# A change to a kernel

A Trainium2 kernel in raw Bass. Each change is traced through the code before it is run; then its result is given, and at the end why.

## The inputs

From the reference program:

~~~python
D_MODEL = 1024
BATCH = 1
SEQ = 512
DEPTH = 2
GRID_W = 64
CTX_LEN = 256
HEAD_DIM = 64
ATT_HEADS = (D_MODEL // 2) // HEAD_DIM
ATT_KV_HEADS = ATT_HEADS // 4
ATT_GROUP = ATT_HEADS // ATT_KV_HEADS
ATT_WIDTH = ATT_HEADS * HEAD_DIM
KV_WIDTH = ATT_KV_HEADS * HEAD_DIM
WINDOW = 128
BLOCK = 128
ROPE_BASE = 10000.0
RWKV_HEADS = (D_MODEL // 2) // HEAD_DIM
RWKV_WIDTH = RWKV_HEADS * HEAD_DIM
DECAY_LORA = 64
ICLR_LORA = 64
GATE_LORA = 128
MLP_HIDDEN = 4 * D_MODEL
N_EVEN = (DEPTH + 1) // 2
N_ODD = DEPTH // 2
NORM_EPS = 1e-6
GN_EPS = 64e-5
ATT_SPLITS = (ATT_WIDTH, KV_WIDTH, KV_WIDTH)
RWKV_SPLITS = (RWKV_WIDTH, RWKV_WIDTH, RWKV_WIDTH, DECAY_LORA, DECAY_LORA, ICLR_LORA, ICLR_LORA, GATE_LORA)
ATT_IN_WIDTH = ATT_WIDTH + 2 * KV_WIDTH
RWKV_IN_WIDTH = 3 * RWKV_WIDTH + 2 * DECAY_LORA + 2 * ICLR_LORA + GATE_LORA
AB_IN_WIDTH = ATT_IN_WIDTH + RWKV_IN_WIDTH
MIX_WIDTH = ATT_WIDTH + RWKV_WIDTH
F32 = jnp.float32
_drawn_inputs = setup_inputs
def setup_inputs(seed: int = 0) -> dict:
    key = jax.random.key(seed)
    ks = jax.random.split(key, 26)
    D = D_MODEL
    def nrm(k, shape, s):
        return jax.random.normal(k, shape, F32) * s
    return {
        'x': nrm(ks[0], (BATCH, SEQ, D), 1.0),
        'c': nrm(ks[1], (BATCH, D), 1.0),
        'ctx': nrm(ks[2], (BATCH, CTX_LEN, D), 1.0),
        'c_ctx': nrm(ks[3], (D,), 1.0),
        'mod_w': nrm(ks[4], (DEPTH, D, 6 * D), 0.5 * D ** -0.5),
        'mod_b': nrm(ks[5], (DEPTH, 6 * D), 0.02),
        'norm_g': 1.0 + nrm(ks[6], (DEPTH, 4, D), 0.02),
        'mlp_w1': nrm(ks[7], (DEPTH, D, MLP_HIDDEN), D ** -0.5),
        'mlp_w2': nrm(ks[8], (DEPTH, MLP_HIDDEN, D), MLP_HIDDEN ** -0.5),
        'ab_w_in': nrm(ks[9], (N_EVEN, D, AB_IN_WIDTH), D ** -0.5),
        'ab_w_out': nrm(ks[10], (N_EVEN, MIX_WIDTH, D), MIX_WIDTH ** -0.5),
        'att_sink': nrm(ks[11], (N_EVEN, ATT_HEADS), 0.5),
        'rwkv_mu': jax.random.uniform(ks[12], (N_EVEN, RWKV_IN_WIDTH), F32, 0.0, 1.0),
        'rwkv_w0': nrm(ks[13], (N_EVEN, 2, RWKV_WIDTH), 0.5),
        'rwkv_w2': nrm(ks[14], (N_EVEN, 2, DECAY_LORA, RWKV_WIDTH), 0.5 * DECAY_LORA ** -0.5),
        'rwkv_a0': nrm(ks[15], (N_EVEN, 2, RWKV_WIDTH), 0.5),
        'rwkv_a2': nrm(ks[16], (N_EVEN, 2, ICLR_LORA, RWKV_WIDTH), 0.5 * ICLR_LORA ** -0.5),
        'rwkv_g2': nrm(ks[17], (N_EVEN, GATE_LORA, RWKV_WIDTH), GATE_LORA ** -0.5),
        'rwkv_kk': 0.85 + nrm(ks[18], (N_EVEN, RWKV_WIDTH), 0.05),
        'rwkv_ka': 1.0 + nrm(ks[19], (N_EVEN, RWKV_WIDTH), 0.05),
        'rwkv_rk': nrm(ks[20], (N_EVEN, RWKV_HEADS, HEAD_DIM), 0.1),
        'rwkv_ln_w': 1.0 + nrm(ks[21], (N_EVEN, RWKV_WIDTH), 0.02),
        'rwkv_ln_b': nrm(ks[22], (N_EVEN, RWKV_WIDTH), 0.02),
        'conv_w_in': nrm(ks[23], (N_ODD, D, 3 * D), D ** -0.5),
        'conv_w': nrm(ks[24], (N_ODD, 3, D), 3.0 ** -0.5),
        'conv_w_out': nrm(ks[25], (N_ODD, D, D), D ** -0.5),
    }
def setup_inputs(seed=0):
    import zlib
    import numpy as np
    out = dict(_drawn_inputs(seed))
    spreads = {}
    factors = {'norm_g': 2.715,
     'att_sink': 64.0,
     'rwkv_w2': 2.894,
     'rwkv_kk': 61.21,
     'rwkv_ka': 2.758,
     'rwkv_ln_w': 38.814,
     'rwkv_ln_b': 34.924}
    for name, (base, spread) in spreads.items():
        noise = np.random.default_rng([zlib.crc32(name.encode()), seed]).standard_normal(out[name].shape)
        drawn = base * np.exp(spread * noise) if base else spread * noise
        out[name] = __import__('jax').numpy.asarray(drawn.astype(out[name].dtype))
    for name, factor in factors.items():
        out[name] = (out[name] * factor).astype(out[name].dtype)
    return out
~~~

## The kernel

This version passes the check below. Parts that the changes do not touch are left out, as marked.

~~~python
_PRM = [("modb0", 48), ("modb1", 48), ("g00", 8), ("g01", 8), ("g02", 8), ("g03", 8), ("g10", 8), ("g11", 8),
        ("g12", 8), ("g13", 8), ("mu", 15), ("w0", 8), ("a0", 8), ("kk", 4), ("ka", 4), ("rk", 4), ("lnw", 4),
        ("lnb", 4), ("cw", 24), ("sink", 8), ("c", 16)]
_CST = [("ident", 128), ("ones", 128), ("onesh", 128), ("scan", 768), ("upper", 64), ("upper_eq", 64), ("lower", 64),
        ("lvl1", 64), ("lvl1t", 64), ("eye64", 64), ("lvl", 5 * 64)]
_CSA = [("rot", 128), ("sel", 512), ("cos", 512), ("sin", 512), ("band_lo", 128), ("band_hi", 128)]
def _columns(table):
    at, out = 0, {}
    for name, n in table:
        out[name] = (at, n)
        at += n
    return out, at
# ... lines 13 to 39 left out
def build(nc, A):
# ... lines 41 to 45 left out
    MUL, ADD, SUB, MAX, MIN = ALU.mult, ALU.add, ALU.subtract, ALU.max, ALU.min
    P = 128
    T = A["x"].shape[2]
    C = A["ctx"].shape[2]
# ... lines 50 to 56 left out
    Q = 64
    G = 2 * N // P
    GD = N // P
# ... lines 60 to 71 left out
    def sb(stack, name, shape, dt=F32):
        return stack.enter_context(nc.sbuf_tensor(own(name), shape, dt))
    def sems(stack, *names):
        return [stack.enter_context(nc.semaphore(own(n))) for n in names]
# ... lines 76 to 92 left out
    psum = [top.enter_context(nc.psum_tensor(f"bank{i}", [P, 1024], F32)) for i in range(4)]
    def bank(i, lo=0, hi=512):
        return psum[i // 2][:, (i % 2) * 512 + lo:(i % 2) * 512 + hi]
# ... lines 96 to 120 left out
    def keep_warm(n, out, width=512):
        for _ in range(n):
            nc.tensor.matmul(out[:, 0:width], K("ones"), cst[:, 0:width], start=True, stop=True)
# ... lines 124 to 131 left out
    def act_hi(act, n, W, up=0):
# ... lines 133 to 135 left out
        nc.scalar.activation(W[0][n % 2][:], raw[n % 2][:], ACT.Copy).then_inc(hi_ready[n % 2], 1)
# ... lines 137 to 177 left out
    both = ((lambda s, m: 2 * (2 * s + m), (C, N)), (lambda s, m: 2 * (2 * s + m) + 1, (0, C)))
    with ExitStack() as st:
# ... lines 180 to 183 left out
        S = sems(st, "const_in", "x_in", "csig", "cs_ready", "eps_ready", "mod_ready", "sq_ready", "sq_used",
                 "ssum_done", "root_ready", "row_copied", "col_done", "hf_ready", "hs_ready", "hhi_ready", "h_even",
                 "h_odd", "dve_chain")
# ... lines 187 to 190 left out
        with nc.Block() as block:
# ... lines 192 to 202 left out
            def _(act):
# ... lines 204 to 219 left out
                for i in range(S_IN // 2):
                    for s in range(2):
                        act.wait_ge(mod_used[s], i + 1)
                    nc.scalar.activation(rows[:, 512 * i:512 * (i + 1)], bank(4 + i)[0:2], ACT.Copy)\
                        .then_inc(row_copied, 1)
                act.wait_ge(mod_ready, 1)
                for k in range(KT):
# ... lines 227 to 233 left out
                    if odd:
                        i.then_inc(hs_ready, 1)
                        act.wait_ge(hs_ready, k // 2 + 1)
                        i = nc.scalar.activation(hT[0][:, k], hf[k % 4], ACT.Copy)
# ... lines 238 to 240 left out
            def _(pe):
                def modulation(n):
                    pe.wait_ge(raw_loaded[n % 2], 16 * (n // 2 + 1))
                    at = (n % 2) * 256
                    for k in range(KT):
                        last = nc.tensor.matmul(bank(4 + n // 2, at, at + 256)[0:2], cs[:, k, :], raw[n % 2][:, k, :],
# ... lines 247 to 264 left out
                keep_warm(6, bank(6))
# ... lines 266 to 268 left out
            def _(dve):
# ... lines 270 to 279 left out
                link(nc.vector.tensor_tensor(mod0[:], bank(1, 0, 32).rearrange("p (m c) -> p m c", c=2),
                                             R("modb0", 0, 16).unsqueeze(2).to_broadcast([P, 16, 2]), ADD))
                dve.sem_inc(mod_ready, 1)
                for c in range(2):
                    link(nc.vector.scalar_tensor_tensor(nsc[:, c, :], mod0[:, 8:16, c], 1.0, R("g00"), ADD, MUL))
# ... lines 285 to 292 left out
                for k in range(0, KT, 2):
# ... lines 294 to 297 left out
                    for c, lo, hi in streams:
                        i = nc.vector.scalar_tensor_tensor(hT[1][:, k, lo:hi], hf[k % 4][:, lo:hi],
                                                           mod0[:, k, c:c + 1], hT[0][:, k, lo:hi].bitcast(F32), ADD,
# ... lines 301 to 311 left out
    with ExitStack() as st:
# ... lines 313 to 315 left out
        S = sems(st, "later_in", "mus_ready", "pad_ready", "pad_used", "mixed", "dve_chain")
# ... lines 317 to 321 left out
        def acc(n, m, lo, hi):
            t = psum[2 * (n % 2) + m]
            return t[:, 512 + lo:512 + hi] if lo < C else t[:, lo - C:hi - C]
        with clear_then_block(S) as block:
# ... lines 326 to 352 left out
            def _(act):
                for n in range(S_IN, S_MOD):
                    for m in range(2):
# ... lines 356 to 362 left out
                        if t < 6:
                            for lo, hi in segs:
                                i = nc.scalar.activation(d[:, lo - first:hi - first], acc(n, m, lo, hi), ACT.Copy)
                        else:
# ... lines 367 to 371 left out
                            for lo, hi in segs:
                                o = 1 + 2 * (lo > 0)
                                i = nc.scalar.activation(pad[j % 2][:, o + lo:o + hi], acc(n, m, lo, hi), ACT.Copy)
                            i.then_inc(pad_ready, 1)
                            for lo, hi in segs:
                                i = nc.scalar.activation(d[:, lo - first:hi - first], acc(n, m, lo, hi), ACT.Copy,
# ... lines 378 to 385 left out
            def _(dve):
# ... lines 387 to 390 left out
                link(nc.vector.tensor_scalar(mus[:, 0, :], R("mu"), -1.0, 1.0, MUL, ADD))
                dve.sem_inc(mus_ready, 1)
                for j in range(15):
# ... lines 394 to 400 left out
                    link(nc.vector.tensor_tensor(nb[:, a:N + 2], pad[j % 2][:, a:N + 2],
                                                 pad[j % 2][:, a + 2:N + 4], ADD))
                    dve.sem_inc(pad_used, 1)
                    dve.wait_ge(tile_free[n % 2][m], nth(n))
                    for lo, hi in segs:
                        o = 2 * (lo > 0)
                        i = nc.vector.scalar_tensor_tensor(d[:, lo - first:hi - first], nb[:, o + lo:o + hi],
                                                           mus[:, 1, j:j + 1], d[:, lo - first:hi - first], MUL, ADD)
# ... lines 409 to 412 left out
    with ExitStack() as st:
        sq = [sb(st, f"ksq{i}", [P, N]) for i in range(2)]
        S = sems(st, "ksq_ready", "knorm_sum", "knorm_used", "vt_done", "dve_chain")
        ksq_ready, knorm_sum, knorm_used, vt_done, dve_chain = S
        with clear_then_block(S) as block:
            @block.tensor
            def _(pe):
                for g in range(GD):
                    last = nc.tensor.transpose(psum[3][:, g * P:(g + 1) * P], kvT[:, 1, g * P:(g + 1) * P], K("ident"))
                last.then_inc(vt_done, 1)
                for p in range(PAIRS):
# ... lines 424 to 426 left out
                    for lo, hi in ((0, 512), (512, N)):
                        last = nc.tensor.matmul(psum[1 + p % 2][:, lo:hi], K("onesh"), sq[p % 2][:, lo:hi],
# ... lines 429 to 431 left out
            def _(act):
                for p in range(PAIRS):
                    act.wait_ge(knorm_sum, p + 1)
                    nc.scalar.activation(nrm[:, p, :], psum[1 + p % 2][:, 0:N], ACT.Sqrt).then_inc(knorm_used, 1)
                act.wait_ge(vt_done, 1)
                nc.scalar.activation(vtok[:].rearrange("p g c -> p (g c)"), psum[3][:, 0:N], ACT.Copy)
# ... lines 438 to 450 left out
    with ExitStack() as st:
# ... lines 452 to 461 left out
        S = sems(st, "sel_ready", "kd_done", "q_done", "kd_ready", "q_ready", "vs_ready", "s_done", "banded",
                 "max_ready", "exp_ready", "pt_done", "pt_ready", "o_done", "o_ready", "ot_done", "inv_ready",
             "dve_chain")
# ... lines 465 to 467 left out
        NU = len(units)
        SLICE = PAIRS * N // (2 * NU)
# ... lines 470 to 478 left out
        with nc.Fori(0, 2) as kv:
            with clear_then_block(S) as block:
                @block.scalar
                def _(act):
                    nc.scalar.activation(selS[:].rearrange("p a c -> p (a c)"),
                                         csa[:, bass.ds(csa_at["sel"][0] + kv * 256, 256)], ACT.Copy)\
                        .then_inc(sel_ready, 1)
                    nc.scalar.activation(vS[:], vtok[:, :, bass.ds(kv * HD, HD)], ACT.Copy).then_inc(vs_ready, 1)
                    act.wait_ge(kd_done, 1)
                    nc.scalar.activation(kd[:, 0:C], psum[0][:, 0:C], ACT.Copy).then_inc(sel_ready, 1)
                    def exponentials(u):
# ... lines 490 to 496 left out
                        nc.scalar.activation(pr[u % 2][:, 0:width(u)], psum[u % 2][:, 0:width(u)], ACT.Exp,
# ... lines 498 to 501 left out
                    def transposed(u):
# ... lines 503 to 506 left out
                        i = nc.scalar.activation(pt[u % 2][:, 0:min(n, 4) * P], bank(4 + u % 2, 0, min(n, 4) * P),
                                                 ACT.Copy)
                        if n == 5:
                            i = nc.scalar.activation(pt[u % 2][:, 4 * P:5 * P], transposed_at(u, 4), ACT.Copy)
# ... lines 511 to 517 left out
                def _(pool):
                    for u in range(NU):
                        pool.wait_ge(inv_ready, u + 1)
                        at = bass.ds(kv * (NU * SLICE) + u * SLICE, SLICE)
                        nc.gpsimd.tensor_tensor(kk_flat[:, at], kk_flat[:, at], nrm_flat[:, at], MUL)
                @block.tensor
                def _(pe):
                    pe.wait_ge(sel_ready, 1)
                    for lo, hi in ((0, C), (C, 512), (512, N)):
                        nc.tensor.matmul(psum[0][:, lo:hi], selS[:, 0, :], kvT[:, 0, lo:hi], start=True, stop=True)
                    for a, lo, hi in ((0, C, 512), (256, 512, N)):
                        last = nc.tensor.matmul(psum[1][:, a:a + hi - lo], selS[:, 1, :], kvT[:, 0, lo:hi],
# ... lines 530 to 535 left out
                    keep_warm(6, bank(6))
                    def scores(u):
                        i, b, h = units[u]
                        r = slice(h * HD, (h + 1) * HD)
# ... lines 540 to 543 left out
                        t = psum[u % 2]
                        nc.tensor.matmul(t[:, 0:C], lhs, kd[r, 0:C], start=True, stop=True)
                        at = C + js[0] * P
                        n0 = min(len(js) * P, 512 - C)
                        last = nc.tensor.matmul(t[:, C:C + n0], lhs, kd[r, at:at + n0], start=True, stop=True)
                        if len(js) == 3:
                            last = nc.tensor.matmul(t[:, 512:512 + P], lhs, kd[r, at + n0:at + n0 + P], start=True,
# ... lines 551 to 566 left out
                    keep_warm(4, bank(6))
                    for u in range(NU):
                        if u in (1, 2):
                            keep_warm(2, bank(7))
# ... lines 571 to 595 left out
                def _(dve):
# ... lines 597 to 603 left out
                    nc.vector.tensor_tensor(tmp[0][:], psum[0][:, C:N], KA("cos"), MUL)
                    link(nc.vector.tensor_tensor(tmp[1][:], psum[1][:, 0:T], KA("sin"), MUL))
                    link(nc.vector.tensor_tensor(kd[:, C:N], tmp[0][:], tmp[1][:], ADD))
                    dve.sem_inc(kd_ready, 1)
                    for i in range(2):
# ... lines 609 to 611 left out
                        link(nc.vector.tensor_tensor(qs[i][:], tmp[0][:], tmp[1][:], ADD))
                        dve.sem_inc(q_ready, 1)
                    bands = [1]
                    def maximum(u):
                        i, b, h = units[u]
                        e, t = u % 4, psum[u % 2]
                        dve.wait_ge(s_done, u + 1)
                        for c, j in enumerate(keys(b)):
                            if j != b:
                                a = C + c * P
                                nc.vector.tensor_tensor(t[:, a:a + P], t[:, a:a + P],
                                                        KA("band_lo" if j < b else "band_hi"), ADD)\
# ... lines 624 to 626 left out
                        link(nc.vector.reduce_max(mx[:, e:e + 1], t[:, 0:width(u)], AX.X))
# ... lines 628 to 630 left out
                    def denominator(u):
                        e = u % 4
                        dve.wait_ge(exp_ready, 2 * u + 2)
                        link(nc.vector.tensor_tensor(den[:, e:e + 1], rs[:, e:e + 1], es[:, e:e + 1], ADD))
# ... lines 635 to 657 left out
    ND = N // Q
    TURNS = (S_OUT - S_MOD) // PAIRS // 2
    WARM = 192
    LVL = 5
# ... lines 662 to 672 left out
    with nc.Fori(0, PAIRS) as p:
        with ExitStack() as st:
# ... lines 675 to 682 left out
            with clear_then_block(S) as block:
                @block.tensor
                def _(pe):
                    pe.wait_ge(lw_in, 1)
                    for kind in range(2):
                        for d in range(2):
                            r = slice(d * HD, (d + 1) * HD)
                            for lo, hi in ((0, 512), (512, N)):
                                last = nc.tensor.matmul(psum[2 * kind + d][:, lo:hi], lws[r, kind, :],
# ... lines 692 to 695 left out
                    keep_warm(5, bank(7))
                    pe.wait_ge(bsum_in, 1)
                    nc.tensor.matmul(bank(0), K("onesh"), bb[:, 0, 0:T], start=True, stop=True).then_inc(bsum_done, 1)
                    keep_warm(2, bank(7))
                @block.scalar
                def _(act):
                    nc.scalar.activation(lws[:], lw[:, p], ACT.Copy).then_inc(lw_in, 1)
                    for kind, (dst, bias) in enumerate(((sg, "w0"), (al, "a0"))):
                        for d in range(2):
                            act.wait_ge(lora_done, 2 * kind + d + 1)
                            nc.scalar.activation(dst[:, d, :], psum[2 * kind + d][:, 0:N], ACT.Sigmoid,
# ... lines 707 to 711 left out
                    nc.scalar.activation(rS[:], rT[:, p, :], ACT.Copy)
                    nc.scalar.activation(kkS[:], kkT[:, p, :], ACT.Copy).then_inc(own_ready, 1)
                    act.wait_ge(exc_ready, 1)
                    nc.scalar.activation(Pv[:], sg[:], ACT.Exp, scale=-DECAY).then_inc(exp_ready, 1)
                    nc.scalar.activation(vs[:, 0, :], vT[:, p, :], ACT.Copy).then_inc(vs_ready, 1)
                    act.wait_ge(vs_ready, 1)
                    nc.scalar.activation(vs[:, 1, 0:C], vs[:, 0, 0:C][:, ::-1], ACT.Copy)
                    nc.scalar.activation(vs[:, 1, C:N], vs[:, 0, C:N][:, ::-1], ACT.Copy).then_inc(vs_ready, 1)
# ... lines 720 to 728 left out
                def _(dve):
                    link = Chain(dve, dve_chain)
                    dve.wait_ge(sig_ready, 2)
                    nc.vector.tensor_tensor_scan(cum[:, 0, :], K("scan"), sg[:, 0, :], 0.0, MUL, ADD)
                    nc.vector.tensor_tensor_scan(cum[:, 1, :][:, ::-1], K("scan"), sg[:, 1, :][:, ::-1], 0.0, MUL,
                                                 ADD).then_inc(cum_ready, 1)
                    ka = prm[:, bass.ds(prm_at["ka"][0] + p, 1)]
                    link(nc.vector.tensor_scalar(oka[:], ka, -1.0, 1.0, MUL, ADD))
                    dve.wait_ge(sig_ready, 4)
                    link(nc.vector.tensor_scalar(kp[:], al[:], ka, oka[:], MUL, ADD))
# ... lines 739 to 758 left out
                    link(nc.vector.tensor_tensor(bb[:, 1, 0:T], kp[:, 0, C:N], kp[:, 1, C:N], ADD))
# ... lines 760 to 771 left out
        with ExitStack() as st:
            att_, btt, ktt, vtt = (sb(st, n, [P, G, P]) for n in ("at_tok", "b_tok", "k_tok", "v_tok"))
            LT, X, XT, W1, MT = (sb(st, n, [P, 2 * G, Q]) for n in ("LT", "X", "XT", "W1", "MT"))
# ... lines 775 to 777 left out
            F, E, GP, U = LT, X, MT, W1
            S = sems(st, "t_done", "t_ready", "pk_done", "lt_done", "l_done", "rb_done", "pk_used", "lt_used",
                     "l_used", "rb_used", "x0_ready", "x0t_done", "xt0_ready", "x_ready", "xt_ready", "tr_done",
                     "w_done", "w_ready", "xx_done", "me_done", "me_ready", "fg_done", "fg_ready",
                     "u_done", "u_ready", "zp_done", "z_ready", "y_done", "dve_chain", "mprod_ready",
                     "mod_done")
            (t_done, t_ready, pk_done, lt_done, l_done, rb_done, pk_used, lt_used, l_used, rb_used, x0_ready, x0t_done,
             xt0_ready, x_ready, xt_ready, tr_done, w_done, w_ready,
             xx_done, me_done, me_ready, fg_done, fg_ready, u_done, u_ready, zp_done, z_ready, y_done, dve_chain,
             mprod_ready, mod_done) = S
            msum = [t[:].rearrange("p d n -> p (d n)") for t in (kt, vs)]
            NBT = 3
            def half(i):
                return slice(i * Q, (i + 1) * Q)
# ... lines 792 to 802 left out
            def cols(i, b):
                return bank(i).rearrange("p (k j) -> p k j", j=Q)
# ... lines 805 to 808 left out
            def by_head(t, k0, k1):
                return t[:, k0:k1, :].rearrange("p (g h) j -> p h g j", h=2)
            with clear_then_block(S) as block:
# ... lines 812 to 819 left out
                def _(pe):
                    def transposes(src, b, out):
                        for g in range(4 * b, 4 * b + 4):
                            at = (g - 4 * b) * P
                            i = nc.tensor.transpose(out[:, at:at + P],
                                                    src[:, 2 * g:2 * g + 2, :].rearrange("p k j -> p (k j)"),
                                                    K("ident"))
                        return i
                    def first_transposes(b):
                        pe.wait_ge(x0_ready, b + 1)
                        if b:
                            pe.wait_ge(xt0_ready, b)
                        transposes(X, b, bank(5)).then_inc(x0t_done, 1)
                    for b in range(NBT):
# ... lines 834 to 840 left out
                                       kt[:, g // GD, (g % GD) * P:(g % GD + 1) * P],
                                       vs[:, g // GD, (g % GD) * P:(g % GD + 1) * P])[i]
                                last = nc.tensor.transpose(bank(i, (g - 4 * b) * P, (g - 4 * b + 1) * P), src,
                                                           K("ident"))
                        last.then_inc(t_done, 1)
                        if b:
                            pe.wait_ge(pk_used, b)
                        for g, h, c in units(b):
                            at = 512 * h + (g - 4 * b) * P
                            w = 2 if is_lat(g) else 1
                            t0 = (g % GD) * P + c * Q
                            last = nc.tensor.matmul(psum[3][half(c), at:at + w * Q], kt[half(h), g // GD, t0:t0 + Q],
                                                    AR[half(h), g, 0:w, half(c)], start=True, stop=True)
                        last.then_inc(pk_done, 1)
                        if b:
                            pe.wait_ge(lt_used, b)
                        keep_warm(1, bank(4), WARM)
                        for g, c, h in by_rows(b):
                            t0, at = (g % GD) * P + c * Q, (2 * (g - 4 * b) + c) * Q
                            last = nc.tensor.matmul(bank(4, at, at + Q)[half(h)], bt[half(h), g // GD, t0:t0 + Q],
                                                    AR[half(h), g, 0, half(c)], start=True, stop=True)
                        last.then_inc(lt_done, 1)
                        pe.wait_ge(t_ready, b + 1)
                        keep_warm(1, bank(2), WARM)
                        for g, c, h in by_rows(b):
                            if is_lat(g):
                                t0, at = (g % GD) * P + c * Q, (g - 4 * b) * Q
                                last = nc.tensor.matmul(bank(2 + h, at, at + Q)[half(c)],
                                                        bt[half(h), g // GD, t0:t0 + Q], AR[half(h), g, 1, half(c)],
                                                        start=True, stop=True)
                        last.then_inc(rb_done, 1)
                        for g, c, h in by_rows(b):
                            t0, at = (g % GD) * P + c * Q, (2 * (g - 4 * b) + c) * Q
                            last = nc.tensor.matmul(bank(0, at, at + Q)[half(h)], AR[half(h), g, 0, half(c)],
                                                    bt[half(h), g // GD, t0:t0 + Q], start=True, stop=True)
                        last.then_inc(l_done, 1)
                        if b:
                            first_transposes(b - 1)
                        keep_warm(1, bank(1))
# ... lines 880 to 888 stand in the diff
                                pe.wait_ge(x_ready, NBT * (lv - 1) + b + 1)
                            else:
                                pe.wait_ge(*((l_used, NBT), (rb_used, NBT), (xt0_ready, NBT))[b])
                                if b:
                                    keep_warm(2, bank(2 * b))
                            for g, c, h in by_rows(b):
                                n, at = 2 * g + c, (g - 4 * b) * Q
# ... lines 896 to 919 stand in the diff
                        for g, h, c in units(b):
                            k = 2 * g + h
                            nc.tensor.matmul(bank(2 * b, (k - 8 * b) * Q, (k - 8 * b + 1) * Q)[half(c)],
                                             MT[half(c), k, :], vtt[half(c), g, h * Q:(h + 1) * Q], start=True,
                                             stop=True)
                        keep_warm(1, bank(2 * b + 1), WARM)
                        for g, h, c in units(b):
                            k, n = 2 * g + h, 2 * g + c
                            last = nc.tensor.matmul(by_chunk(n, b)[half(h)],
                                                    att_[half(c), g, h * Q:(h + 1) * Q], XT[half(c), k, :],
                                                    start=True, stop=True)
                        last.then_inc(me_done, 1)
                    for b in range(NBT):
                        pe.wait_ge(me_ready, b + 1)
                        keep_warm(1, bank(2 * b), 256)
                        for g, h, c in units(b):
                            k = 2 * g + h
                            nc.tensor.matmul(bank(2 * b, (k - 8 * b) * Q, (k - 8 * b + 1) * Q)[half(c)],
                                             XT[half(c), k, :], F[half(c), k, :], start=True, stop=True)
                        if b == 0:
                            pe.wait_ge(me_ready, NBT)
                        if b == 2:
                            pe.wait_ge(fg_ready, 1)
                        keep_warm(1, bank(2 * b + 1), WARM)
                        for g, h, c in units(b):
                            n = 2 * g + c
                            last = nc.tensor.matmul(by_chunk(n, b)[half(h)],
                                                    ktt[half(c), g, h * Q:(h + 1) * Q],
                                                    vtt[half(c), g, h * Q:(h + 1) * Q], start=True, stop=True)
                        last.then_inc(fg_done, 1)
                    pe.wait_ge(fg_ready, NBT - 1)
                    keep_warm(2, bank(2))
                    pe.wait_ge(fg_ready, NBT)
                    def state_out(s):
                        for d in range(2):
                            n, at = ND * d + s, (s - C // Q) * Q
                            for h in range(2):
                                nc.tensor.matmul(bank(2 + d, at, at + Q)[half(h)], Z[half(h), d, s, :],
                                                 AR[half(h), n // 2, 1, half(n % 2)], start=True, stop=True)
                    def own_out(s):
                        for d in range(2):
                            n = ND * d + s
                            g, c = n // 2, n % 2
                            at = (4 * d + (s - C // Q) // 2) * Q
                            for h in range(2):
                                o = bank(4 + c, at, at + Q)[half(h)]
                                nc.tensor.matmul(o, U[half(c), 2 * g + h, :], RBT[half(c), lat(2 * g + h), :],
                                                 start=True, stop=False)
                                last = nc.tensor.matmul(o, vtt[half(c), g, h * Q:(h + 1) * Q],
                                                        RKT[half(c), lat(2 * g + h), :], start=False, stop=True)
                        return last
                    for s in range(ND):
                        pe.wait_ge(z_ready, s + 1)
                        for d in range(2):
                            n = ND * d + s
                            for h in range(2):
                                at = (2 * (s % 2) + d) * Q
                                last = nc.tensor.matmul(bank(6 + h, at, at + Q)[half(n % 2)], E[half(h), n, :],
                                                        Z[half(h), d, s, :], start=True, stop=True)
                        last.then_inc(u_done, 1)
                        keep_warm(1, bank((s + 1) % 2), 256)
                        if s >= C // Q:
                            state_out(s)
                        pe.wait_ge(u_ready, s + 1)
                        for d in range(2):
                            n = ND * d + s
                            g, c = n // 2, n % 2
                            for h in range(2):
                                last = nc.tensor.matmul(bank(s % 2, d * Q, (d + 1) * Q)[half(h)],
                                                        btt[half(c), g, h * Q:(h + 1) * Q], U[half(c), 2 * g + h, :],
                                                        start=True, stop=True)
                        last.then_inc(zp_done, 1)
                        keep_warm(1, bank((s + 1) % 2), 256)
                        if s >= C // Q:
                            last = own_out(s)
                    last.then_inc(y_done, 1)
                    for s in range(2):
                        pe.wait_ge(mod_used[s], TURNS * p + (S_IN // 2 + TURNS))
                    pe.wait_ge(z_ready, ND + 1)
                    for t in range(TURNS):
                        for s in range(2):
                            for m in range(2):
                                at = 4 * t + 2 * s + m
                                last = nc.tensor.matmul(bank(0, at, at + 1),
                                                        msum[s][:, 256 * t + m * P:256 * t + (m + 1) * P],
                                                        K("ones", 0, 1), start=True, stop=True)
                    last.then_inc(mod_done, 1)
                    keep_warm(4, bank(1))
                @block.scalar
                def _(act):
                    def first_xt(b):
                        act.wait_ge(x0t_done, b + 1)
                        nc.scalar.activation(XT[:, 8 * b:8 * b + 8, :], cols(5, b), ACT.Copy).then_inc(xt0_ready, 1)
                    for b in range(NBT):
                        act.wait_ge(t_done, b + 1)
                        for i, dst in enumerate((att_, btt, ktt, vtt)):
                            j = nc.scalar.activation(dst[:, 4 * b:4 * b + 4, :],
                                                     bank(i).rearrange("p (g c) -> p g c", c=P), ACT.Copy)
                        j.then_inc(t_ready, 1)
# ... lines 1019 to 1029 stand in the diff
                        for c in range(2):
                            i = nc.scalar.activation(of_chunks(E, b)[:, :, c, :],
                                                     chunk_bank(b, c).rearrange("p (g j) -> p g j", j=Q), ACT.Copy)
                        i.then_inc(me_ready, 1)
                @block.gpsimd
                def _(pool):
                    pool.wait_ge(pk_done, NBT)
                    with pool.Fori(0, TURNS) as t:
                        for s in range(2):
                            n = S_MOD + s
                            r = raw[n % 2]
                            pool.wait_ge(raw_loaded[n % 2], 16 * TURNS * p + 16 * t + 16 * (n // 2 + 1))
                            nc.gpsimd.tensor_tensor(r[:], r[:], cs[:, :, 0].unsqueeze(2).to_broadcast([P, KT, 256]),
                                                    MUL).then_inc(mprod_ready, 1)
                            for i, w in enumerate((4, 2)):
                                pool.wait_ge(mprod_ready, 6 * t + (3 * s + i + 1))
                                nc.gpsimd.tensor_tensor(r[:, 0:w, :], r[:, 0:w, :], r[:, w:2 * w, :], ADD)\
                                    .then_inc(mprod_ready, 1)
                            pool.wait_ge(mprod_ready, 6 * t + (3 * s + 3))
                            nc.gpsimd.tensor_tensor(msum[s][:, bass.ds(256 * t, 256)], r[:, 0, :], r[:, 1, :], ADD)\
                                .then_inc(mod_used[n % 2], 1)
                @block.vector
                def _(dve):
                    link = Chain(dve, dve_chain)
                    def wide(name, n, lo=0, hi=None):
                        return K(name, lo, hi).unsqueeze(1).to_broadcast([P, n, Q])
                    def wide2(name, n):
                        return K(name).unsqueeze(1).unsqueeze(1).to_broadcast([P, 2, n, Q])
                    nc.vector.memset(Z[:, :, 0, :], 0.0)
                    for b in range(NBT):
                        k0, k1 = lat_blocks(b)
                        g0, g1 = k0 // 2 - 4 * b, k1 // 2 - 4 * b
                        k = slice(8 * b, 8 * b + 8)
                        pp = psum[3][:, :].rearrange("p (h g j) -> p h g j", h=2, j=P)
                        dve.wait_ge(pk_done, b + 1)
                        nc.vector.tensor_tensor(by_head(RKT, lat(k0), lat(k1 - 1) + 1), pp[:, :, g0:g1, Q:P],
                                                wide2("upper_eq", g1 - g0), MUL)
                        nc.vector.tensor_tensor(by_head(MT, 8 * b, 8 * b + 8), pp[:, :, :, 0:Q], wide2("upper", 4),
                                                MUL).then_inc(pk_used, 1)
                        dve.wait_ge(lt_done, b + 1)
                        nc.vector.tensor_tensor(LT[:, k, :], cols(4, b), wide("upper", 8), MUL).then_inc(lt_used, 1)
                        dve.wait_ge(rb_done, b + 1)
                        rb = psum[1][:, :].rearrange("p (h w) -> p h w", h=2)[:, :, g0 * Q:g1 * Q]\
                            .rearrange("p h (g j) -> p h g j", j=Q)
                        nc.vector.tensor_tensor(by_head(RBT, lat(k0), lat(k1 - 1) + 1), rb,
                                                wide2("upper_eq", g1 - g0), MUL).then_inc(rb_used, 1)
                        dve.wait_ge(l_done, b + 1)
                        link(nc.vector.tensor_tensor(X[:, k, :], cols(0, b), wide("lvl1", 8), MUL))
                        dve.sem_inc(l_used, 1)
                        nc.vector.tensor_tensor(X[:, k, :], X[:, k, :], wide("eye64", 8), ADD).then_inc(x0_ready, 1)
                    for lv in range(LVL):
                        for b in range(NBT):
                            dve.wait_ge(w_done, NBT * lv + b + 1)
                            ww = psum[b][:, :].rearrange("p (h w) -> p h w", h=2)[:, :, 0:4 * Q]\
                                .rearrange("p h (g j) -> p h g j", j=Q)
# ... lines 1085 to 1096 stand in the diff
                        nc.vector.tensor_copy(F[:, k, :], cols(2 * b, b))
                        for c in range(2):
                            i = nc.vector.tensor_tensor(of_chunks(GP, b)[:, :, c, :],
                                                        chunk_bank(b, c).rearrange("p (g j) -> p g j", j=Q),
                                                        PC[:, k].rearrange("p (g c) -> p g c", c=2)[:, :, c]
                                                        .unsqueeze(2).to_broadcast([P, 4, Q]), MUL)
                        i.then_inc(fg_ready, 1)
                    dve.wait_ge(fg_ready, NBT)
                    dve.sem_inc(z_ready, 1)
                    for s in range(ND):
                        for d in range(2):
                            n = ND * d + s
                            i = nc.vector.scalar_tensor_tensor(Z[:, d, s + 1, :], Z[:, d, s, :], PC[:, n:n + 1],
                                                               GP[:, n, :], MUL, ADD)
                        link(i)
                        dve.wait_ge(u_done, s + 1)
                        c = s % 2
                        uf = [t[half(c), :, :].rearrange("p (d g h) v -> p d g h v", d=2, h=2)[:, :, s // 2, :, :]
                              for t in (U, F)]
                        up_ = psum[3][half(c), :].rearrange("p (h w) -> p h w", h=2)[:, :, 2 * Q * c:2 * Q * c + 2 * Q]
                        nc.vector.tensor_tensor(uf[0], up_.rearrange("p h (d v) -> p d h v", d=2), uf[1], ADD)\
                            .then_inc(u_ready, 1)
                        dve.wait_ge(zp_done, s + 1)
                        for d in range(2):
                            n = ND * d + s
                            i = nc.vector.scalar_tensor_tensor(Z[:, d, s + 1, :], bank(c, d * Q, (d + 1) * Q),
                                                               PC[:, n:n + 1], Z[:, d, s + 1, :], MUL, ADD)
                        i.then_inc(z_ready, 1)
                        dve.wait_ge(z_ready, s + 2)
                    dve.wait_ge(y_done, 1)
                    own_ = psum[2][:, :].rearrange("p (c d s j) -> p d s c j", c=2, d=2, j=Q)
                    for d in range(2):
                        y = yS[:] if d == 0 else yS[:][:, ::-1]
                        if d == 0:
                            link(nc.vector.tensor_copy(y, bank(2)))
                        else:
                            link(nc.vector.tensor_tensor(y, bank(3), y, ADD))
                        y4 = y.rearrange("p (s c j) -> p s c j", c=2, j=Q)
                        link(nc.vector.tensor_tensor(y4, own_[:, d], y4, ADD))
                    nc.vector.tensor_copy(rT[:, p, :], yS[:])
                    dve.wait_ge(mod_done, 1)
                    nc.vector.tensor_tensor(mod[:, bass.ds(4 * TURNS * p + 16, 4 * TURNS)], bank(0, 0, 4 * TURNS),
                                            prm[:, bass.ds(4 * TURNS * p + 16, 4 * TURNS)], ADD)
# ... lines 1140 to 1144 left out
    with ExitStack() as st:
# ... lines 1146 to 1148 left out
        S = sems(st, "g2_in", "mean_done", "yc_ready", "gsq_ready", "var_done", "root_ready", "yn_ready", "ys_ready",
                 "gate_done", "o_ready", "hi_made", "dve_chain", "lo_made")
        (g2_in, mean_done, yc_ready, gsq_ready, var_done, root_ready, yn_ready, ys_ready, gate_done, o_ready, hi_made,
         dve_chain, lo_made) = S
        with clear_then_block(S) as block:
# ... lines 1154 to 1173 left out
            def _(act):
# ... lines 1175 to 1184 left out
                nc.scalar.activation(h[0][:, 0:PAIRS, :], attT, ACT.Copy).then_inc(hi_made, 1)
# ... lines 1186 to 1190 left out
                for i in range(PAIRS):
                    act.wait_ge(o_ready, i + 1)
                    nc.scalar.activation(h[0][:, PAIRS + i, :], rT[:, i, :], ACT.Copy).then_inc(hi_made, 1)
            @block.vector
            def _(dve):
                link = Chain(dve, dve_chain)
                for i in range(PAIRS):
                    dve.wait_ge(mean_done, i + 1)
                    nc.vector.scalar_tensor_tensor(rT[:, i, :], bank(i), -1.0 / HD, rT[:, i, :], MUL, ADD)\
# ... lines 1200 to 1204 left out
                for i in range(PAIRS):
                    dve.wait_ge(ys_ready, i + 1)
                    link(nc.vector.tensor_tensor(rT[:, i, :], rT[:, i, :], vT[:, i, C:N], ADD))
# ... lines 1208 to 1220 left out
    class SquareSum:
# ... lines 1222 to 1225 left out
        def add(self, dve, t):
# ... lines 1227 to 1229 left out
            if t:
                nc.vector.tensor_tensor(self.acc[:], self.acc[:], self.sq[:], ADD).then_inc(self.ready, 1)
# ... lines 1232 to 1235 left out
    def dense(n0, nb, evac, W, h, squares=None, beside=None):
        with nc.Block() as block:
# ... lines 1238 to 1270 left out
            def _(act):
                for j in range(nb):
                    n = n0 + j
                    for m in range(2):
# ... lines 1275 to 1277 left out
                        nc.scalar.activation(evac(2 * j + m), bank(2 * (n % 2) + m), ACT.Copy)\
                            .then_inc(tile_free[n % 2][m], 1)
    def norms(layer, g_post, gate_tile, g_pre=None, pre_layer=None, pre_tile=None, n0=None):
        with ExitStack() as st:
# ... lines 1282 to 1288 left out
            x_ready, h_ready = (x_even, x_odd), (h_even, h_odd)
# ... lines 1290 to 1293 left out
            with clear_then_block(S) as block:
# ... lines 1295 to 1300 left out
                def _(act):
                    for r in range(rounds):
                        if r:
                            for k in range(KT):
                                act.wait_ge(x_ready[k % 2], k // 2 + 1)
# ... lines 1306 to 1311 left out
                    if rounds == 1:
                        for k in range(KT):
                            act.wait_ge(x_ready[k % 2], k // 2 + 1)
# ... lines 1315 to 1317 left out
                    for k in range(KT):
                        act.wait_ge(hf_ready, k + 1)
                        f = hf[k % 4][:]
                        if k % 2:
                            nc.scalar.activation(f, f, ACT.Identity, bias=shift(k), scale=1.0).then_inc(hs_ready, 1)
                            act.wait_ge(hs_ready, k // 2 + 1)
                            i = nc.scalar.activation(h[0][:, k], f, ACT.Copy)
# ... lines 1325 to 1327 left out
                if rounds == 2:
                    @block.tensor
                    def _(pe):
                        keep_warm(6, bank(5))
# ... lines 1332 to 1335 left out
                        keep_warm(5, bank(5))
                        pe_block(pe, n0, W, h, parts=one, ready=lambda k: (h_ready[k % 2], k // 2 + 1))
                @block.vector
                def _(dve):
# ... lines 1340 to 1344 left out
                    if g_pre:
                        link(nc.vector.scalar_tensor_tensor(nsc[:, 3, :], mod[:, pre_at + KT:pre_at + 2 * KT],
                                                            1.0, R(g_pre), ADD, MUL))
                    dve.wait_ge(root_ready, 1)
                    link(nc.vector.reciprocal(rst[0][:], rst[0][:]))
                    for k0 in range(0, KT, 2):
# ... lines 1351 to 1354 left out
                        nc.vector.tensor_tensor(x[:, k0, :], x[:, k0, :], yb[:, k0, :], ADD).then_inc(x_even, 1)
# ... lines 1356 to 1368 left out
                    for k in range(0, KT, 2):
# ... lines 1370 to 1373 left out
                        nc.vector.scalar_tensor_tensor(h[1][:, k], hf[k % 4][:], shift(k), h[0][:, k].bitcast(F32),
                                                       ADD, SUB).then_inc(h_even, 1)
                @block.gpsimd
                def _(pool):
                    if rounds == 2:
                        pool_lo(pool, n0, W)
                    for k in range(1, KT, 2):
                        pool.wait_ge(t_ready, k + 1)
                        nc.gpsimd.tensor_tensor(x[:, k, :], x[:, k, :], yb[:, k, :], ADD).then_inc(x_odd, 1)
# ... lines 1383 to 1388 left out
    def mlp(n0, last_phase):
        with ExitStack() as st:
# ... lines 1391 to 1397 left out
            with clear_then_block(S) as block:
# ... lines 1399 to 1422 left out
                def _(act):
                    def quarter(up, ahead):
                        for j in range(8):
                            n = n0 + j
                            if j < 4:
                                for m in range(2):
# ... lines 1429 to 1435 left out
                                    nc.scalar.activation(hid[0][:, t], sq[t % 2][:], ACT.Copy).then_inc(hid_hi, 1)
# ... lines 1437 to 1443 left out
                def _(dve):
                    def quarter(up, first, last=False):
                        for j in range(8):
                            n = n0 + j
                            for m in range(2):
# ... lines 1449 to 1456 left out
                                else:
# ... lines 1458 to 1462 left out
                                    else:
                                        i = nc.vector.tensor_tensor(yb[:, c, :], o, yb[:, c, :], ADD)
# ... lines 1465 to 1483 left out
    with ExitStack() as st:
        gates = sb(st, "gates", [P, 2 * KT, T])
        u = sb(st, "u", [P, KT, T + 2])
        S = sems(st, "chi_ready", "clo_ready", "conv_chain")
        chi_ready, clo_ready, conv_chain = S
        conv = gates[:, KT:2 * KT, :]
        def convolution(dve):
# ... lines 1491 to 1493 left out
            for k in range(KT):
# ... lines 1495 to 1499 left out
                for tap in (0, 2):
                    link(nc.vector.scalar_tensor_tensor(c, u[:, k, tap:tap + T],
                                                        R("cw", tap * KT + k, tap * KT + k + 1), c, MUL, ADD))
# ... lines 1503 to 1506 left out
        with nc.Block() as block:
# ... lines 1508 to 1512 left out
            def _(pe):
                keep_warm(5, bank(6))
                pe_block(pe, S_COUT, W, h, parts=one, ready=lambda k: (clo_ready, k + 1))
            @block.scalar
            def _(act):
                for k in range(KT):
                    nc.scalar.activation(h[0][:, k], conv[:, k, :], ACT.Copy).then_inc(chi_ready, 1)
# ... lines 1520 to 1537 left out
def kernel(**inputs):
# ... lines 1539 to 1543 left out
    T, C, D = v["x"].shape[1], v["ctx"].shape[1], v["x"].shape[2]
# ... lines 1545 to 1573 left out
    at, n = _columns(_PRM)
# ... lines 1575 to 1592 left out
~~~

## The check

Each version is built for the chip and then run in the instruction-level simulator with its race detector on. The run must end, and the outputs must be finite and agree with the reference within bounds. A version can fail by a data race, a semaphore race, a deadlock, NaN or inf, wrong values, a read of memory that it has not written, or a refusal by the build. The simulator fills memory that was never written with NaN and refuses most reads of bytes that still belong to an earlier tile.

## Change 1, to the kernel above

~~~diff
--- before.py
+++ after.py
@@ -880,9 +880,12 @@
                     pe.wait_ge(pk_used, NBT)
                     keep_warm(5, bank(6))
                     first_transposes(NBT - 1)
-                    def next_x(lv, b):
-                        pe.wait_ge(xt_ready, NBT * lv + b + 1)
-                        transposes(XT, b, bank(2 * b + 1)).then_inc(tr_done, 1)
+                    def next_xt(lv, b):
+                        t = NBT * lv + b
+                        pe.wait_ge(x_ready, t + 1)
+                        if t >= 2:
+                            pe.wait_ge(xt_ready, t - 1)
+                        transposes(X, b, bank(6 + t % 2)).then_inc(tr_done, 1)
                     for lv in range(LVL):
                         for b in range(NBT):
                             if lv:
@@ -896,24 +899,26 @@
                                 last = nc.tensor.matmul(bank(2 * b + h, at, at + Q)[half(c)], LT[half(h), n, :],
                                                         X[half(h), n, :], start=True, stop=True)
                             last.then_inc(w_done, 1)
-                            keep_warm(1, bank(6), WARM)
+                            if lv:
+                                next_xt(lv - 1, b)
                         for b in range(NBT):
                             pe.wait_ge(w_ready, NBT * lv + b + 1)
+                            if lv:
+                                pe.wait_ge(xt_ready, NBT * (lv - 1) + b + 1)
                             for g, h, c in units(b):
-                                k = 2 * g + h
-                                last = nc.tensor.matmul(bank(2 * b, (k - 8 * b) * Q, (k - 8 * b + 1) * Q)[half(c)],
-                                                        W1[half(c), k, :], XT[half(c), k, :], start=True, stop=True)
+                                k, at = 2 * g + h, (g - 4 * b) * Q
+                                last = nc.tensor.matmul(bank(2 * b + c, at, at + Q)[half(h)], XT[half(c), k, :],
+                                                        W1[half(c), k, :], start=True, stop=True)
                             last.then_inc(xx_done, 1)
-                            keep_warm(1, bank(6), WARM)
-                            if b and lv < LVL - 1:
-                                next_x(lv, b - 1)
-                        if lv < LVL - 1:
-                            next_x(lv, NBT - 1)
+                            keep_warm(1, bank(2 * b, 256, 512), WARM)
+                    for b in range(NBT):
+                        next_xt(LVL - 1, b)
+                        keep_warm(1, bank(2 * b), WARM)
                     def by_chunk(n, b):
                         at = (n // 2 - 4 * b) * Q
                         return chunk_bank(b, n % 2)[:, at:at + Q]
                     for b in range(NBT):
-                        pe.wait_ge(xt_ready, NBT * (LVL - 1) + b + 1)
+                        pe.wait_ge(xt_ready, NBT * LVL if b == 0 else NBT * (LVL - 1) + b + 1)
                         if b == 2:
                             pe.wait_ge(me_ready, 1)
                         keep_warm(1, bank(2 * b), 256)
@@ -1019,11 +1024,13 @@
                         if b:
                             first_xt(b - 1)
                     first_xt(NBT - 1)
-                    for lv in range(LVL - 1):
+                    for lv in range(LVL):
                         for b in range(NBT):
-                            act.wait_ge(tr_done, NBT * lv + b + 1)
-                            nc.scalar.activation(X[:, 8 * b:8 * b + 8, :], cols(2 * b + 1, b), ACT.Copy)\
-                                .then_inc(x_ready, 1)
+                            t = NBT * lv + b
+                            act.wait_ge(tr_done, t + 1)
+                            act.wait_ge(xx_done, t + 1)
+                            nc.scalar.activation(XT[:, 8 * b:8 * b + 8, :], cols(6 + t % 2, b), ACT.Copy)\
+                                .then_inc(xt_ready, 1)
                     for b in range(NBT):
                         act.wait_ge(me_done, b + 1)
                         nc.scalar.activation(F[:, 8 * b:8 * b + 8, :], cols(2 * b, b), ACT.Copy)
@@ -1085,12 +1092,11 @@
                             m = K("lvl", lv * Q, (lv + 1) * Q).unsqueeze(1).unsqueeze(1).to_broadcast([P, 2, 4, Q])
                             nc.vector.tensor_tensor(by_head(W1, 8 * b, 8 * b + 8), ww, m, MUL).then_inc(w_ready, 1)
                         for b in range(NBT):
-                            k = slice(8 * b, 8 * b + 8)
-                            if lv == 0:
-                                dve.wait_ge(xt0_ready, b + 1)
                             dve.wait_ge(xx_done, NBT * lv + b + 1)
-                            nc.vector.tensor_tensor(XT[:, k, :], XT[:, k, :], cols(2 * b, b), ADD)\
-                                .then_inc(xt_ready, 1)
+                            xx = psum[b][:, :].rearrange("p (c w) -> p c w", c=2)[:, :, 0:4 * Q]\
+                                .rearrange("p c (g j) -> p c g j", j=Q)
+                            xb = by_head(X, 8 * b, 8 * b + 8)
+                            nc.vector.tensor_tensor(xb, xb, xx, ADD).then_inc(x_ready, 1)
                     for b in range(NBT):
                         k = slice(8 * b, 8 * b + 8)
                         dve.wait_ge(fg_done, b + 1)
~~~

### Trace

1. The hunks.
- PE helper: `next_x` becomes `next_xt`. It transposes `X` block b into `bank(6 + t % 2)`, waits on `x_ready` and `xt_ready`, and increments `tr_done`.
- PE level loop: `next_xt(lv - 1, b)` follows the W matmuls, and a wait on `xt_ready` is added. The second product swaps operands and writes `bank(2 * b + c)[half(h)]`. `keep_warm` moves to `bank(2 * b, 256, 512)`. A tail of three `next_xt(LVL - 1, b)` with `keep_warm(1, bank(2 * b), WARM)` is added, and the following wait becomes 15 for b = 0.
- ACT: 15 copies from banks 6/7 into `XT`, with waits on `tr_done` and `xx_done`, incrementing `xt_ready`.
- DVE: the `xt0_ready` wait goes. The add updates `X` from `psum[b]` and increments `x_ready`.

2. Values. Before, with `out = lhsT.T @ rhs`, DVE added W1ᵀ·XT to XT, so X gained (XT)ᵀ·W1. The new matmul has `lhsT = XT[half(c), k]` and `rhs = W1[half(c), k]`, which is that term. X holds head h on partitions and chunk `n = 2 * g + c` on its middle index (`X[half(h), n, :]`). The output lies at partitions `half(h)`, bank 2b+c, columns (g−4b)·64. `xx` is indexed p, c, g, j. `by_head(X, ...)` splits the middle index as (g, 2) and puts the 2 first, so c meets c. Shapes are [128, 2, 4, 64] on all three operands, with one PSUM input. The transposes map X[h, 2g+c] to XT[c, 2g+h]. The values agree.

3. Counts and deadlock. `x_ready` gets 15 increments from DVE, `tr_done` 12 + 3 = 15 from PE, `xt_ready` 15 from ACT, `xx_done` 15. Each semaphore has one incrementing engine.
- lv = 1, b = 0: PE waits `x_ready` ≥ 1, runs W, then `next_xt(0, 0)` with t = 0. ACT needs `tr_done` ≥ 1 and `xx_done` ≥ 1, both issued earlier.
- t = 2: PE waits `xt_ready` ≥ 1, which needs only t = 0.
- Second loop, lv = 1: `xt_ready` ≥ b+1 needs t = b, already issued.
- Tail, t = 14: waits `x_ready` ≥ 15 and `xt_ready` ≥ 13. Then `xt_ready` ≥ 15 follows from `tr_done` = 15.
Every wait is met by work issued ahead of it.

4. Banks 6 and 7. Transpose t overwrites the bank that ACT read at t−2, and `pe.wait_ge(xt_ready, t - 1)` covers that read. At t = 1 bank 7 is written first since DVE read `psum[3]`; `pe.wait_ge(pk_used, NBT)` is on the MT instruction, the second of the two DVE readers in its FIFO queue. `keep_warm(5, bank(6))` precedes t = 0 on PE. The Trainium skill, "PSUM — Partial Sum Buffer", states that matmuls start and complete in program order. Later PE writes to banks 6/7 come after `xt_ready` ≥ 15. That wait explains the changed constant.

5. XT. ACT's write at t waits `xx_done` ≥ t+1, the last PE reader of the old block. The next PE reader at level lv+1 waits `xt_ready` ≥ t+1. At lv = 0 XT comes from `first_xt`. With the DVE wait gone, PE's own `(xt0_ready, NBT)` wait at b = 2 of the first loop precedes all second products. ACT's overwrite follows `first_xt` through that wait and `xx_done`.

6. X. Does DVE's add at level lv overtake a PE read? The readers are the W matmuls of lv and `next_xt(lv - 1, b)` (at lv = 0 `first_transposes(b)` instead), all issued before the products that raise `xx_done`, on which DVE waits. DVE's previous write of the block reaches its next read through `x_ready`, PE and `xx_done`; at lv = 0 through `x0_ready` in `first_transposes`. The later ACT write of `F` is to LT only by alias `F, E = LT, X`; E = X is written after `me_done`, past all transposes of X.

7. Second products in banks 2b and 2b+1. DVE's `ww` read of `psum[b]` is covered by `w_ready` ≥ 3·lv+b+1. The next W matmuls into the same banks wait `x_ready` ≥ 3(lv−1)+b+1, raised by the add that read them. Do two row tiles write one bank? Row tile c goes to bank 2b+c, so each bank gets one row tile, with h choosing the column tile. Each matmul has `start=True, stop=True` and nothing accumulates.

8. The new `keep_warm(1, bank(2 * b, 256, 512), WARM)`. It expands to `out[:, 0:192]`, so it writes `psum[b]` columns 256 to 448 on all 128 partitions, since `K("ones")` has 128 columns. That is bank 2b. It is issued directly after `last.then_inc(xx_done, 1)` with no wait. DVE, released by `dve.wait_ge(xx_done, NBT * lv + b + 1)`, reads `xx`: columns 0 to 256 of bank 2b and 512 to 768 of `psum[b]`, all partitions. The bytes are disjoint. Is the bank shared in time?
- lv = 0, b = 0: `xx_done` reaches 1 when the last product completes. PE is then writing the filler into bank 0, and DVE is free to read bank 0 at that moment.
- What DVE does before this read is the W1 multiplies, which wait on `w_done` values raised before the filler. No wait names a semaphore raised at or after it; the filler carries no increment.
- In the other direction PE waits for `x_ready` of this block only in the next level, after the filler.
- lv = 2, b = 1 repeats this in bank 2, and lv = 4, b = 2 in bank 4: 15 times per pair.
The same PSUM page states that a TensorE write and a VectorE read on one bank and quadrant collide even on disjoint columns, with a `PSUM_COLLISION` error and wrong reads, and that PSUM is to be guarded by bank, not address. The removed filler went to bank 6, which no engine read in this loop. The pair is unordered on every schedule. A detector that compares only bytes would not see it.

9. Tail filler `keep_warm(1, bank(2 * b), WARM)` writes columns 0 to 192 of bank 2b. It follows `next_xt(4, b)`, whose `x_ready` ≥ 12+b+1 means DVE's last read of `psum[b]` is complete. That write is ordered.

10. After the tail. `keep_warm(1, bank(2 * b), 256)` and the ME products come after `x_ready` ≥ 15. `chunk_bank` is defined in lines left out; bank 6 or 7 is free after `xt_ready` ≥ 15, and banks 0 to 5 after `x_ready` ≥ 15. No buffer is added.

11. Weighing. Values, counts and the SBUF orderings close in steps 2 to 7, 9 and 10. The one fault is step 8: a PE write into bank 2b with nothing ordering it against DVE's read of that bank, first at p = 0, lv = 0, b = 0. The check counts a PSUM bank conflict as a data race, so that failure is forecast. The remaining chance of a pass rests on the columns being disjoint.

Verdict before the run: it fails with a data race (chance of passing: 22 in 100).

### Result

The version failed with a data race.

~~~text
PsumBankConflict: PSUM bank conflict (core 0): DVE READ(bank0) and the earlier PE WRITE(bank0) both use PSUM bank 0, partitions 0-31, and nothing orders them: the earlier instruction is PE instruction #1765 and engine DVE is only synchronized with PE instructions through #1764.
Prior Instruction I-2908 :  PE Matmult out=[dt.float32@bank0_set+256:[[1024, 128], [1, 192]]] in=[dt.float32@cst_set:[[1856, 128], [1, 192]], dt.float32@cst_set+128:[[1856, 128], [1, 128]]] start_tensor_calc=True stop_tensor_calc=True tile_size=(128, 128) tile_position=(0, 0) 
Current Instruction I-4140 : DVE TensorTensor wait:S[xx_done]>=1 out=[dt.float32@X_set:[[1536, 128], [64, 2], [128, 4], [1, 64]]] in=[dt.float32@X_set:[[1536, 128], [64, 2], [128, 4], [1, 64]], dt.float32@bank0_set:[[1024, 128], [512, 2], [1, 256]]] op=AluOpType.add  update:S[x_ready]++1
~~~

## Trying a fix

Step 8 already found this. PE #1765 is its filler, writing `[1, 192]` at `bank0_set+256` behind the product that raises `xx_done`; DVE I-4140 waits only `xx_done>=1`, covering PE through #1764. A repair must put that same-bank write before the increment.

~~~diff
--- before.py
+++ after.py
@@ -904,4 +904,5 @@
                         for b in range(NBT):
                             pe.wait_ge(w_ready, NBT * lv + b + 1)
+                            keep_warm(1, bank(2 * b, 256, 512), WARM)
                             if lv:
                                 pe.wait_ge(xt_ready, NBT * (lv - 1) + b + 1)
@@ -911,5 +912,4 @@
                                                         W1[half(c), k, :], start=True, stop=True)
                             last.then_inc(xx_done, 1)
-                            keep_warm(1, bank(2 * b, 256, 512), WARM)
                     for b in range(NBT):
                         next_xt(LVL - 1, b)
~~~

After `w_ready` DVE has finished reading `psum[b]`, and its next read there waits on `xx_done`, raised by a product that PE issues after the filler. Both neighbours are then ordered. Every product has `start=True`, so the filler's written-bits cannot alter a value, and no count or buffer changes. The residual risk is a second fault in the new transpose chain through banks 6 and 7 that the first error hid; steps 3 to 7 speak against one. Chance of passing: 91 in 100.

The patched version passed the check.

The run confirms that the patched version has no unordered access left that the check finds; it was not run on a chip. The patch cures the fault and keeps all fillers, but each now precedes its block's products instead of following them. The cause's "A repair must put that same-bank write before the increment" is too strong: issuing the filler after a wait on that block's `x_ready` and ahead of the block's next `w_done` increment would also order it, and leaving it out would remove the conflict.

## Why change 1 failed

The deciding rule, which the Trainium skill states in "PSUM — Partial Sum Buffer", is that accesses of two engines to PSUM must be ordered by bank and quadrant, not by address. Before the change the filler went to `bank(6)`, which no engine read in that loop.

A chip would be harmed when the two overlap: that page reports `PSUM_COLLISION` even on disjoint columns, and that colliding reads mostly return wrong data (not run here).

The trace in hindsight. Step 8 decided it, and the message names its pair. The result settles the doubt left in steps 8 and 11: disjoint columns did not keep the pair from being reported. Step 10 rested on `chunk_bank`, which is left out; the patched version keeps the lines that use it and passes. Step 7's one row tile per bank follows from the printed matmul, where the same `c` picks `half(c)` of the operands and `bank(2 * b + c, ...)`. Step 9's ordered tail filler holds by the code, and the patched version keeps that line unchanged. No second fault was named.

To carry over. When a filler matmul is moved to another PSUM bank, check that it is ordered against every access of another engine to that bank and quadrant. A filler issued after the increment that releases a read there needs a wait for that read. Unused columns of the same bank and quadrant give no protection.
